# A change to a kernel

A Trainium2 kernel in raw Bass. Each change is traced through the code before it is run; then its result is given, and at the end why.

## The inputs

From the reference program:

~~~python
D_MODEL = 1024
BATCH = 1
SEQ = 256
DEPTH = 2
DEC_BATCH = 8
DEC_SEQ = 4
PAST_LEN = 2048
PAGE_SIZE = 128
N_A_LAYERS = DEPTH // 2
N_B_LAYERS = DEPTH - N_A_LAYERS
N_DENSE = (DEPTH + 1) // 2
N_MOE = DEPTH // 2
CONV_CH = D_MODEL
CONV_W = 31
HEAD_DIM = 64
N_HEADS = D_MODEL // HEAD_DIM
N_KV_HEADS = 4
GROUP = N_HEADS // N_KV_HEADS
WINDOW = 128
BLOCK = WINDOW
NUM_BUCKETS = 32
MAX_DISTANCE = 128
D_FF = 2816
N_EXPERTS = 8
TOP_K = 2
D_FF_EXPERT = 3584
EPS = 1e-6
kernel_name = 'yoco_conformer_swa_sink_moe_step'
_drawn_inputs = setup_inputs
def setup_inputs(seed: int = 0) -> dict:
    key = jax.random.key(seed)
    ks = iter(jax.random.split(key, 40))
    def nrm(shape, scale):
        return jax.random.normal(next(ks), shape, jnp.float32) * scale
    def gain(shape):
        return 1.0 + nrm(shape, 0.02)
    HD = N_HEADS * HEAD_DIM
    return {
        'x_prompt': nrm((BATCH, SEQ, D_MODEL), 1.0),
        'x_sample': nrm((DEC_BATCH, DEC_SEQ, D_MODEL), 1.0),
        'state_conv': nrm((N_A_LAYERS, DEC_BATCH, CONV_W - 1, CONV_CH), 0.5),
        'cache_k_win': nrm((DEC_BATCH, WINDOW, N_KV_HEADS, HEAD_DIM), 1.0),
        'cache_v_win': nrm((DEC_BATCH, WINDOW, N_KV_HEADS, HEAD_DIM), 1.0),
        'g_conv_norm': gain((N_A_LAYERS, D_MODEL)),
        'w_pw1': nrm((N_A_LAYERS, D_MODEL, 2 * CONV_CH), D_MODEL ** -0.5),
        'b_pw1': nrm((N_A_LAYERS, 2 * CONV_CH), 0.02),
        'w_dw': nrm((N_A_LAYERS, CONV_W, CONV_CH), CONV_W ** -0.5),
        'b_dw': nrm((N_A_LAYERS, CONV_CH), 0.02),
        'g_ln': gain((N_A_LAYERS, CONV_CH)),
        'b_ln': nrm((N_A_LAYERS, CONV_CH), 0.02),
        'w_pw2': nrm((N_A_LAYERS, CONV_CH, D_MODEL), CONV_CH ** -0.5),
        'b_pw2': nrm((N_A_LAYERS, D_MODEL), 0.02),
        'g_kv_norm': gain((D_MODEL,)),
        'w_kv': nrm((D_MODEL, 2 * N_KV_HEADS * HEAD_DIM), D_MODEL ** -0.5),
        'g_k_norm': gain((HEAD_DIM,)),
        'g_attn_norm': gain((N_B_LAYERS, D_MODEL)),
        'w_q': nrm((N_B_LAYERS, D_MODEL, HD), D_MODEL ** -0.5),
        'g_q_norm': gain((N_B_LAYERS, HEAD_DIM)),
        'sinks': nrm((N_B_LAYERS, N_HEADS), 1.0),
        'w_o': nrm((N_B_LAYERS, HD, D_MODEL), HD ** -0.5),
        'rel_bias': nrm((NUM_BUCKETS, N_HEADS), 0.5),
        'g_ffn_norm': gain((N_DENSE, D_MODEL)),
        'w_gate': nrm((N_DENSE, D_MODEL, D_FF), D_MODEL ** -0.5),
        'w_up': nrm((N_DENSE, D_MODEL, D_FF), D_MODEL ** -0.5),
        'w_down': nrm((N_DENSE, D_FF, D_MODEL), D_FF ** -0.5),
        'g_moe_norm': gain((N_MOE, D_MODEL)),
        'w_router': nrm((N_MOE, D_MODEL, N_EXPERTS), D_MODEL ** -0.5),
        'w_e_gate': nrm((N_MOE, N_EXPERTS, D_MODEL, D_FF_EXPERT), D_MODEL ** -0.5),
        'w_e_up': nrm((N_MOE, N_EXPERTS, D_MODEL, D_FF_EXPERT), D_MODEL ** -0.5),
        'w_e_down': nrm((N_MOE, N_EXPERTS, D_FF_EXPERT, D_MODEL), D_FF_EXPERT ** -0.5),
    }
def setup_inputs(seed=0):
    import zlib
    import numpy as np
    out = dict(_drawn_inputs(seed))
    spreads = {}
    factors = {'g_kv_norm': 8.09,
     'g_attn_norm': 27.073,
     'g_q_norm': 35.761,
     'sinks': 18.446,
     'g_ffn_norm': 3.633,
     'b_ln': 2.754,
     'g_moe_norm': 8.0}
    for name, (base, spread) in spreads.items():
        noise = np.random.default_rng([zlib.crc32(name.encode()), seed]).standard_normal(out[name].shape)
        drawn = base * np.exp(spread * noise) if base else spread * noise
        out[name] = __import__('jax').numpy.asarray(drawn.astype(out[name].dtype))
    for name, factor in factors.items():
        out[name] = (out[name] * factor).astype(out[name].dtype)
    return out
~~~

## The kernel

This version passes the check below. Parts that the changes do not touch are left out, as marked.

~~~python
from contextlib import ExitStack
import numpy as np
import concourse.bass as bass
from concourse import mybir
F32 = mybir.dt.float32
F32R = mybir.dt.float32r
I32 = mybir.dt.int32
ALU = mybir.AluOpType
ACT = mybir.ActivationFunctionType
AX = mybir.AxisListType
P = 128
D = 1024
KT_D = D // P
SEQ, NB, DS = 256, 8, 4
NS = NB * DS
T = SEQ + NS
TT = [(0, 128), (128, 128), (256, NS)]
CW = 31
HD, NH, NKV, GR = 64, 16, 4, 4
WIN = 128
# ... lines 21 to 30 left out
LAND, RING = 6, 4
RAW = 4
# ... lines 33 to 37 left out
PICKS_AT = 9
NOT_HERE = 4096.0
DVE_CHANNELS = [0, 2, 4, 6]
PE_CHANNELS = [1, 3, 5, 7]
# ... lines 42 to 47 stand in the diff
DOWN_UNITS = -(-KT_D * FH // BPU)
U_PW1 = 0
U_PW2 = U_PW1 + KT_D
U_GU = [U_PW2 + KT_D // 2, 0]
# ... lines 52 to 55 left out
U_V = U_K + 1
U_Q = U_V + 1
U_O = U_Q + KT_D // 2
DENSE = U_O + KT_D // 2
# ... lines 60 to 70 left out
for _name, _n in (("ident", P), ("mean_d", P), ("mean_head", P), ("ones", P), ("before", P),
                  ("iota", SLOTS), ("own_new", 4 * NS), ("tie", NE * NE), ("eps", 1)):
# ... lines 73 to 77 left out
def build(nc, io):
    with ExitStack() as ctx:
        def sb(name, shape, dt=F32, stack=ctx):
            return stack.enter_context(nc.sbuf_tensor(name, shape, dt))
        def sem(name):
            return ctx.enter_context(nc.semaphore(name))
        bank = [ctx.enter_context(nc.psum_tensor(f"bank{i}", [P, 512], F32)) for i in range(8)]
        STAT, MEAN = bank[7], bank[6]
        land = [sb(f"land{i}", [P, UNIT]) for i in range(LAND)]
        w_hi = [sb(f"w_hi{i}", [P, UNIT], F32R) for i in range(RING)]
        w_lo = [sb(f"w_lo{i}", [P, UNIT], F32R) for i in range(RING)]
# ... lines 89 to 94 left out
        sd, rr = stats[:, 0, :], stats[:, 1, :]
        raw = sb("raw", [P, RAW, T])
        g_q8 = sb("g_q8", [P, 1])
        phases = [0]
        def phase(*tensors):
            phases[0] += 1
            with ExitStack() as stack:
                return [sb(f"{n}_{phases[0]}", s, dt, stack) for n, s, dt in tensors]
        conv_mem = phase(("H_hi", [P, KT_D, T], F32R), ("H_lo", [P, KT_D, T], F32R),
                         ("gate_s", [P, 2, T], F32), ("Up", [P, KT_D, SEQ + CW - 1], F32),
                         ("Us", [P, KT_D, NB, DS + CW - 1], F32), ("C", [P, KT_D, T], F32),
                         ("win", [P, NB, DS, CW], F32), ("odd", [P, SEQ], F32), ("w_dw", [P, KT_D, CW], F32),
# ... lines 107 to 109 left out
        _, _, gate_f, A_hi, A_lo = phase(
            ("H_hi", [P, KT_D, T], F32R), ("H_lo", [P, KT_D, T], F32R), ("gate_f", [P, 2, T], F32),
            ("A_hi", [P, FH + 1, T], F32R), ("A_lo", [P, FH + 1, T], F32R))
        attn = [("H_hi", [P, KT_D, T], F32R), ("H_lo", [P, KT_D, T], F32R),
                ("Q", [P, KT_D, T], F32), ("K", [P, 2, T], F32), ("V", [P, 3, 256], F32),
                ("KC", [P, 2, NB, WIN + DS], F32), ("VC", [WIN, NB, 256], F32),
                ("small", [P, 2, 32], F32)]
        _, _, Q, K, V, KC, VC, small, G_hi, G_lo = phase(
            *attn, ("G_hi", [P, KT_D, T], F32R), ("G_lo", [P, KT_D, T], F32R))
        bias, S, pT, SS, bias_o = phase(
# ... lines 120 to 125 stand in the diff
        bias_n = small[:, 0, 28:28 + DS]
        r_tok = small[:, 1, 28:31]
        pTc = sq[:].rearrange("p a t -> p (a t)")[:, 0:512]
        pTn = stats[:].rearrange("p a t -> p (a t)")[0:NS, 0:512]
# ... lines 130 to 137 left out
        (d_hi0, d_hi1, d_lo0, d_lo1, oe_hi, oe_lo, pick, PT, tok, slot_row, back_row, empty_row, slot_gate, next_gate,
         slot_of, gate_of, lg, rt, cmp_, top, trips, xe_hi, xe_lo, xt, silu_g, he, _, heT_hi, heT_lo, y_tok1, y_tok2) = phase(
# ... lines 140 to 142 left out
        Hm, H_tok, zero_rows = phase(*moe, ("Hm", [P, KT_D, T], F32), ("H_tok", [P, 3, D], F32),
                                     ("zero_rows", [SLOTS, D], F32))[-3:]
        oe = phase(*moe[:4], ("oe", [SLOTS, D], F32))[-1]
# ... lines 146 to 150 left out
        def c(name):
            return con[:, CON[name][0]:CON[name][1]]
        ident = c("ident")
        router = vec[:, VEC["router"][0]:VEC["router"][1]].rearrange("p (k e) -> p k e", k=KT_D)
        landed = [sem(f"landed{i}") for i in range(LAND)]
        hi_done = sem("hi_done")
        split = sem("split")
        used = sem("used")
        d_hi_done = sem("d_hi_done")
        d_split = sem("d_split")
        d_used = sem("d_used")
        in_vec, in_con, in_rel, in_state = (sem(n) for n in ("in_vec", "in_con", "in_rel", "in_state"))
        in_x = [sem(f"in_x{i}") for i in range(4)]
        sq_first = [sem("sq_first_even"), sem("sq_first_odd")]
        sq_ready, sq_summed, sd_ready, rr_ready = (sem(n) for n in
                                                   ("sq_ready", "sq_summed", "sd_ready", "rr_ready"))
        sq_added = sem("sq_added")
        raw_ready, h_hi_ready = sem("raw_ready"), sem("h_hi_ready")
        h_ready = [sem("h_ready_even"), sem("h_ready_odd")]
        dve_seq = sem("dve_seq")
        rel_sum, rb_ready, rb_stored = sem("rel_sum"), sem("rb_ready"), sem("rb_stored")
        sig_ready, u_ready, up_zero = sem("sig_ready"), sem("u_ready"), sem("up_zero")
        diag_ready, diag_used, cp_ready = (sem(n) for n in ("diag_ready", "diag_used", "cp_ready"))
        in_dw, cs_ready = (sem(n) for n in ("in_dw", "cs_ready"))
        c_ready, mean_ready, xc_ready, ln_ready = (
            sem(n) for n in ("c_ready", "mean_ready", "xc_ready", "ln_ready"))
        pw2_done, x_conv = sem("pw2_done"), sem("x_conv")
        g_scaled, silu_ready, a_raw, a_hi_ready, a_ready = (
            sem(n) for n in ("g_scaled", "silu_ready", "a_raw", "a_hi_ready", "a_ready"))
        down_done, x_ffn = sem("down_done"), sem("x_ffn")
        kq_done, kq_sq, kq_ms, kq_sd, kq_ready = (
# ... lines 182 to 187 stand in the diff
            sem(n) for n in ("pT_done", "pT_ready", "pv_done", "o_hi_ready", "o_ready"))
        kq_copied = sem("kq_copied")
        qz_zero, kq_scaled, rt_done, rt_ready = (sem(n) for n in ("qz_zero", "kq_scaled", "rt_done", "rt_ready"))
        qz_ready, kc_ready, in_bias_s = sem("qz_ready"), sem("kc_ready"), sem("in_bias_s")
        wo_done, x_attn = sem("wo_done"), sem("x_attn")
        hm_ready, lg_done, lg_ready, htok_done, htok_ready, ex_ready, sel_ready, pos_done, route_ready = (
            sem(n) for n in ("hm_ready", "lg_done", "lg_ready", "htok_done", "htok_ready", "ex_ready",
                             "sel_ready", "pos_done", "route_ready"))
        h_stored, rt_inverse, htok_scaled, rows_placed, rows_ready, gates_ready, xt_ready, oe_hi_ready, zero_made, pick_zero, zero_stored, rows_seen, gate_kept = (
            sem(n) for n in ("h_stored", "rt_inverse", "htok_scaled", "rows_placed", "rows_ready", "gates_ready",
                             "xt_ready", "oe_hi_ready", "zero_made", "pick_zero",
                             "zero_stored", "rows_seen", "gate_kept"))
        P_ready, gathered, xe_hi_ready, xe_ready, PT_done, PT_ready = (
            sem(n) for n in ("P_ready", "gathered", "xe_hi_ready", "xe_ready", "PT_done", "PT_ready"))
        esilu_ready, he_ready, heT_done, heT_hi_ready, heT_ready = (
            sem(n) for n in ("esilu_ready", "he_ready", "heT_done", "heT_hi_ready", "heT_ready"))
        oe_ready, oe_lo_ready, y_done, y_added, y_placed, y_free, y_loaded, back_ready = (
            sem(n) for n in ("oe_ready", "oe_lo_ready", "y_done", "y_added", "y_placed", "y_free", "y_loaded", "back_ready"))
        stored, conv_stored, kv_stored = sem("stored"), sem("conv_stored"), sem("kv_stored")
        STEPS = [(0, 0), (0, 1), (1, 0), (1, 1), None, (2, 0), (2, 1), (3, 0), (3, 1)]
        TURNS = [0]
        for _step in STEPS:
            TURNS.append(TURNS[-1] + (2 if _step is None else _step[1] + 1))
        owner = [i for i in range(len(STEPS)) for _ in range(TURNS[i + 1] - TURNS[i])]
        OUT_STEPS = [i for i, _step in enumerate(STEPS) if _step is None or _step[0] % 2 == 1]
        FIRST_UNITS = [(0, 0), (0, 1), (1, 0), (1, 1)]
        def sample_out(rows, ng, i):
            return bank[6][rows, 256 * ng:256 * ng + 256].rearrange("p (b i g t) -> p i g b t", b=NB, i=2, g=GR)[:, i]
        def sample_rows(dst, rows, ng):
            return dst[rows, GR * ng:GR * ng + GR, SEQ:T].rearrange("p g (b t) -> p g b t", b=NB)
        def unit_read(n):
# ... lines 219 to 230 left out
            if n == U_K:
                return kq_done, 2
            if n == U_V:
                return v_done, 1
            if n < U_O:
                return kq_done, 2 + 2 * (n - U_Q) + 2
            return wo_done, 2 * (n - U_O) + 2
        USED_BEFORE = KT_D + 2 * (FH + DOWN_UNITS - 1)
        def added(q, k):
            return (KT_D - 2) * (q - 2) + k
        def square_home(q, k):
# ... lines 242 to 248 stand in the diff
                return P3[:, :, 0:w]
            return S[:, P_HOME[s], 0:GR * w].rearrange("p (g s) -> p g s", g=GR)
        def toeplitz(head, n_heads, rows, first, cols):
            per_head = P * RLEN
            return bass.AP(tensor=io["rel_rows"].tensor, offset=head * per_head + first,
                           ap=[[RLEN - 1, rows], [per_head, n_heads], [1, cols]])
# ... lines 255 to 258 left out
        def _(sp):
            for i in range(4):
                sp.dma_start(X[:, 2 * i:2 * i + 2, :], io["x"][:, 2 * i:2 * i + 2, :]).then_inc(in_x[i], 16)
            for n in range(DENSE):
# ... lines 263 to 268 left out
            def expert_pass(first_trip):
                with sp.Fori(0, NE) as e:
                    trip = sp.snap(first_trip + e)
                    for u in range(UPE):
                        ch, j = divmod(u, 3)
                        if u < LAND:
                            sp.wait_ge(split, DENSE - LAND + 1 + u)
                        if j < 2:
                            sp.wait_ge(split, trip * (2 * NCH) + (DENSE + 2 * (ch - 2) + j + 1))
                        else:
                            sp.wait_ge(d_split, trip * NCH + (ch + 1))
                        slot = (DENSE + u) % LAND
# ... lines 281 to 295 left out
        def _(pe):
# ... lines 297 to 317 left out
            def mean_of_sum(q):
# ... lines 319 to 321 left out
                pe.matmul(STAT[:, 0:T], c("mean_d"), sq[:, 1, :], start=False, stop=True).then_inc(sq_summed, 1)
# ... lines 323 to 394 left out
            for half in range(2):
# ... lines 396 to 412 left out
                for d in range(KT_D):
                    if KT_D * half + d >= 2:
                        pe.wait_ge(x_ffn, KT_D * half + d - 1)
                    for i in range(FH):
                        f = FH * half + i
                        unit, blk = divmod(FH * d + i, BPU)
# ... lines 419 to 428 left out
            for t in range(2):
# ... lines 430 to 433 left out
                last.then_inc(kq_done, 1)
                if t == 0:
                    mean_of_sum(3)
            def head_mean(i):
                pe.wait_ge(kq_sq, i + 1)
                if i >= 2:
                    pe.wait_ge(kq_sd, i - 1)
# ... lines 441 to 443 left out
            for i, (t0, nt) in enumerate(TT):
                for k in range(KT_D):
                    a = k * 256
                    last = mm3(bank[2 + i // 2][0:nt, 256 * (i % 2):256 * (i % 2) + 256],
                               H(k, t0, t0 + nt), (w_hi[U_V % RING][:, a:a + 256], w_lo[U_V % RING][:, a:a + 256]),
                               k == 0, k == KT_D - 1)
                if i < 2:
                    head_mean(i)
            last.then_inc(v_done, 1)
            pe.wait_ge(rr_ready, 4)
# ... lines 454 to 459 stand in the diff
                pe.wait_ge(kq_copied, t + 1 if t < 2 else max(2, t - 1))
                if t == 2:
                    pe.wait_ge(v_ready, 1)
                for k in range(KT_D):
                    if t == 0:
                        wait_h(4, k)
                    last = mm3(bank[t % 4][:, 0:T], wblock(n, KT_D * (t % 2) + k), G(k),
                               k == 0, k == KT_D - 1)
# ... lines 468 to 505 stand in the diff
                    for _ in range(FILL):
                        pe.matmul(bank[4][:, 0:256], ident, con[:, 0:256], start=True, stop=True)
                pe.wait_ge(pn_ready, s + 1)
                for m in range(TURNS[s], TURNS[s + 1]):
# ... lines 510 to 512 left out
                    for g in range(GR):
                        out = bank[4 + m % 2][:, P * g:P * g + P]
                        if STEPS[s] is None:
                            src = SS[:, g, 0:WIN] if kb == 0 else SS[:, g, WIN:WIN + NS]
                            last = pe.transpose(out if kb == 0 else out[0:NS, :], src, ident)
# ... lines 518 to 520 left out
            def attend(s):
                if STEPS[s] is None:
# ... lines 523 to 525 left out
                    for ng in range(2):
                        out = bank[6][:, 256 * ng:256 * ng + 256]
                        pe.matmul(out, V[0:NS, 2, P * ng:P * ng + P],
                                  pTn.rearrange("p (b n r) -> p b n r", b=NB, n=2)[:, :, ng, :], start=True, stop=False)
                        for b in range(NB):
                            a = 64 * b + 32 * ng
                            last = pe.matmul(out[:, 32 * b:32 * b + 32], VC[:, b, P * ng:P * ng + P],
                                             pTc[:, a:a + 32], start=False, stop=(b == NB - 1))
                    last.then_inc(pv_done, 1)
                    return
                n, b = STEPS[s]
# ... lines 537 to 539 left out
                for kb in range(b + 1):
                    m = TURNS[s] + kb
                    pe.wait_ge(pT_ready, m + 1)
                    last = pe.matmul(bank[6 + b][HD * i:HD * i + HD, :], V[:, kb, HD * n:HD * n + HD],
# ... lines 544 to 552 stand in the diff
                if s >= 1:
                    attend(s - 1)
                turn_probs(s)
            attend(len(STEPS) - 1)
            def squares_of(src):
                for i, (t0, nt) in enumerate(TT):
                    pe.matmul(STAT[0:nt, i:i + 1], src[:, t0:t0 + nt], c("mean_d")[:, 0:1], start=False, stop=False)
            def route_sums(k):
                pe.wait_ge(hm_ready, k + 1)
                if k == 0:
                    pe.wait_ge(pick_zero, 1)
                    pe.matmul(STAT[:, 0:32], ident, pick[:, 0, 0:32], start=True, stop=False)
# ... lines 565 to 569 left out
                for i, (t0, nt) in enumerate(TT):
                    last = pe.matmul(STAT[0:nt, 8 + NE * i:8 + NE * i + NE], Hm[:, k, t0:t0 + nt], router[:, k, :],
                                     start=False, stop=False)
                if k == KT_D - 1:
                    pe.matmul(STAT[:, 0:32], ident, pick[:, 0, 0:32], start=False, stop=True).then_inc(lg_done, 1)
# ... lines 575 to 582 left out
            for d in range(KT_D):
                n = U_O + d // 2
# ... lines 585 to 716 left out
        def _(act):
# ... lines 718 to 720 left out
            def hi_to(m):
                nonlocal n_hi
                while n_hi < min(m, DENSE):
                    n = n_hi
                    act.wait_ge(landed[n % LAND], 16 * (n // LAND + 1))
                    if n >= RING:
                        act.wait_ge(*unit_read(n - RING))
                    cols = DOWN_LAST * P if n in (U_DOWN[0] + DOWN_UNITS - 1, U_DOWN[1] + DOWN_UNITS - 1) else UNIT
                    act.copy(w_hi[n % RING][:, 0:cols], land[n % LAND][:, 0:cols]).then_inc(hi_done, 1)
                    n_hi += 1
            def square(q, src, k):
# ... lines 732 to 737 left out
                act.activation(dst, src[:, k, :], ACT.Square).then_inc(sq_ready, 1)
            def root(q):
                act.wait_ge(sq_summed, KT_D * (q + 1) if q < 2 else 2 * KT_D + q - 1)
                act.activation(sd[:], STAT[:, 0:T], ACT.Sqrt, bias=c("eps")).then_inc(sd_ready, 1)
            def h_hi(a, k, dst):
                m = h_number(a, k)
                act.wait_ge(raw_ready, m + 1)
                act.copy(dst[:, k, :], raw[:, m % RAW, :]).then_inc(h_hi_ready, 1)
# ... lines 746 to 762 left out
            def conv_out(m):
                act.wait_ge(diag_used, len(GROUPS) * (m + 1))
                act.activation(C[:, PE_CHANNELS[m], 0:SEQ], bank[4 + m % 2][:, 0:SEQ], ACT.Identity,
                               bias=v("b_dw", PE_CHANNELS[m])).then_inc(cp_ready, 1)
# ... lines 767 to 770 left out
            for j in range(KT_D):
# ... lines 772 to 775 left out
                act.activation(gate_s[:, j % 2, :], bank[2 * (j % 2) + 1][:, 0:T], ACT.Sigmoid,
                               bias=v("b_g", j)).then_inc(sig_ready, 1)
# ... lines 778 to 792 left out
            for k in range(KT_D):
# ... lines 794 to 796 left out
                act.activation(raw[:, m % RAW, :], C[:, k, :], ACT.Silu, bias=v("b_ln", k)).then_inc(raw_ready, 1)
# ... lines 798 to 804 left out
            hi_to(U_GU[0] + 3)
            root(2)
            hi_to(U_GU[0] + RING)
            act.wait_ge(conv_stored, 32)
            for half in range(2):
                for i in range(FH):
                    f = FH * half + i
                    hi_to(U_GU[half] + i + RING)
# ... lines 813 to 817 left out
                    act.copy(A_hi[:, f % (FH + 1), :], raw[:, f % RAW, :]).then_inc(a_hi_ready, 1)
                for d in range(KT_D):
                    hi_to(U_DOWN[half] + min(DOWN_UNITS, FH * d // BPU) + RING)
# ... lines 821 to 825 left out
                if half == 0:
                    hi_to(U_GU[1] + 3)
            root(3)
            act.dma_start(KC[:], io["kc"]).then_inc(in_kc, 16)
            act.dma_start(VC[:], io["vc"]).then_inc(in_vc, 16)
            hi_to(U_K + RING)
            def head_copy(i):
                act.wait_ge(kq_done, i + 1)
                act.copy(K[:, i, :] if i < 2 else Q[:, i - 2, :], bank[i if i < 2 else (i - 2) % 4][:, 0:T]).then_inc(kq_copied, 1)
            def head_square(i):
                src = K[:, i, :] if i < 2 else Q[:, i - 2, :]
                act.wait_ge(kq_scaled, i + 1)
                if i >= 2:
                    act.wait_ge(kq_ms, i - 1)
# ... lines 840 to 848 stand in the diff
            head_square(1)
            act.wait_ge(h_ready[0], 5 * KT_D // 2)
            act.wait_ge(h_ready[1], 5 * KT_D // 2)
            head_root(0)
# ... lines 853 to 855 left out
            act.copy(r_tok[0:NS, 2:3], bank[6][0:NS, 2:3]).then_inc(rt_ready, 1)
            act.wait_ge(rt_ready, 1)
            for i, (t0, nt) in enumerate(TT):
                last = act.activation(V[0:nt, i, :], bank[2 + i // 2][0:nt, 256 * (i % 2):256 * (i % 2) + 256],
# ... lines 860 to 865 stand in the diff
                    head_root(2 + t - 1)
# ... lines 867 to 875 stand in the diff
                act.wait_ge(nm_ready, s + 1)
                for g in range(GR):
                    if STEPS[s] is None:
                        part = SS[:, g, :]
                    else:
                        part = probs(s)[:, g, :]
# ... lines 882 to 891 stand in the diff
                    for ng in range(2):
                        for i in range(2):
                            rows = slice(HD * i, HD * i + HD)
                            last = act.copy(sample_rows(H_hi, rows, ng), sample_out(rows, ng, i))
                else:
                    n, b = STEPS[s]
                    ng = n // 2
# ... lines 899 to 905 stand in the diff
                    exps(s + 1)
                if s - 1 in OUT_STEPS:
                    o_hi(s - 1)
                for m in range(TURNS[s], TURNS[s + 1]):
                    act.wait_ge(pT_done, m + 1)
                    if m >= 2:
                        act.wait_ge(pv_done, owner[m - 2] + 1)
                    if STEPS[s] is not None:
                        act.copy(pT[:, m % 2, :], bank[4 + m % 2][:, :]).then_inc(pT_ready, 1)
                    elif m == TURNS[s]:
# ... lines 916 to 921 stand in the diff
                    for two in range(2):
                        for dst, first, cols in ((bias_c, P - 1, WIN), (bias_n, 2 * P - 1, DS)):
                            act.dma_start(dst[64 * two:64 * two + 64, :],
                                          bass.AP(tensor=io["rel_rows"].tensor, offset=first,
                                                  ap=[[per_head, NH], [RLEN - 1, DS], [1, cols]])).then_inc(in_bias_s, 16)
            o_hi(len(STEPS) - 1)
            def expert_hi(trip, ch, j):
                u = 3 * ch + j
                act.wait_ge(landed[(DENSE + u) % LAND], trip * (16 * UPE // LAND) + 16 * ((DENSE + u) // LAND + 1))
                if j < 2:
                    n = DENSE + 2 * ch + j
                    if n < DENSE + RING:
                        act.wait_ge(*unit_read(n - RING))
                    else:
                        act.wait_ge(used, trip * (2 * NCH) + USED_BEFORE + n - RING - DENSE + 1)
                    act.copy(w_hi[n % RING][:], land[(DENSE + u) % LAND][:]).then_inc(hi_done, 1)
                else:
                    act.wait_ge(d_used, trip * NCH + ch + 1)
                    act.copy(d_hi[ch % 2][:], land[(DENSE + u) % LAND][:]).then_inc(d_hi_done, 1)
# ... lines 941 to 960 left out
            act.activation(rt[:], STAT[:, 0:3], ACT.Sqrt, bias=c("eps")).then_inc(sd_ready, 1)
# ... lines 962 to 1025 left out
        def _(dve):
            count = [0]
            def seq(ins):
                count[0] += 1
                ins.then_inc(dve_seq, 1)
                dve.wait_ge(dve_seq, count[0])
            n_lo = 0
            def lo_to(m):
                nonlocal n_lo
                while n_lo < min(m, DENSE):
                    n = n_lo
                    cols = DOWN_LAST * P if n in (U_DOWN[0] + DOWN_UNITS - 1, U_DOWN[1] + DOWN_UNITS - 1) else UNIT
                    dve.wait_ge(hi_done, n + 1)
                    dve.tensor_tensor(w_lo[n % RING][:, 0:cols], land[n % LAND][:, 0:cols],
                                      w_hi[n % RING][:, 0:cols].bitcast(F32), ALU.subtract).then_inc(split, 1)
                    n_lo += 1
            def inverse_root(q):
                dve.wait_ge(sd_ready, q + 1)
                dve.reciprocal(rr[:], sd[:]).then_inc(rr_ready, 1)
# ... lines 1045 to 1050 left out
            def add_square(q, k):
# ... lines 1052 to 1054 left out
                dve.tensor_tensor(sq_sum[:], sq_sum[:], sq[:, k % 2, :], ALU.add).then_inc(sq_added, 1)
            def gained(a, gain, k):
                m = h_number(a, k)
                dve.wait_ge(h_ready[m % 2], m // 2 - 1)
                dve.tensor_scalar(raw[:, m % RAW, :], X[:, k, :], v(gain, k), None, ALU.mult).then_inc(raw_ready, 1)
# ... lines 1060 to 1082 left out
            def tap(j, w):
# ... lines 1084 to 1092 left out
                else:
                    dve.wait_ge(dve_seq, tap_done[w % 2])
                    ins = dve.scalar_tensor_tensor(out=acc, in0=x, scalar=w_dw[:, j, w:w + 1], in1=acc,
# ... lines 1096 to 1099 left out
                if w == CW - 1:
                    dve.wait_ge(dve_seq, count[0])
                    dve.tensor_tensor(C[:, j, 0:SEQ], C[:, j, 0:SEQ], odd[:], ALU.add).then_inc(c_ready, 1)
            def sample_conv(j):
# ... lines 1104 to 1111 left out
                dve.tensor_scalar(out, out, v("b_dw", j), None, ALU.add).then_inc(cs_ready, 1)
# ... lines 1113 to 1115 left out
            for j in range(KT_D):
# ... lines 1117 to 1123 left out
                dve.scalar_tensor_tensor(out=Up[:, j, CW - 1:CW - 1 + SEQ], in0=bank[2 * (j % 2)][:, 0:SEQ],
                                         scalar=v("b_a", j), in1=gate_s[:, j % 2, 0:SEQ],
                                         op0=ALU.add, op1=ALU.mult).then_inc(u_ready, 1)
# ... lines 1127 to 1152 left out
            for d in range(KT_D):
                dve.wait_ge(pw2_done, d + 1)
                dve.scalar_tensor_tensor(out=X[:, d, :], in0=bank[PW2_BANK[d]][:, 0:T], scalar=v("b_pw2", d),
                                         in1=X[:, d, :], op0=ALU.add, op1=ALU.add).then_inc(x_conv, 1)
# ... lines 1157 to 1168 left out
            for half in range(2):
                for i in range(FH):
# ... lines 1171 to 1176 left out
                    if i < FH - 1:
                        lo_to(U_GU[half] + i + RING)
# ... lines 1179 to 1184 left out
                    dve.tensor_tensor(raw[:, f % RAW, :], gate_f[:, f % 2, :], bank[2 * (f % 2) + 1][:, 0:T],
                                      ALU.mult).then_inc(a_raw, 1)
                for d in range(KT_D):
                    lo_to(U_DOWN[half] + min(DOWN_UNITS, FH * d // BPU) + RING)
# ... lines 1189 to 1191 left out
                    seq(dve.tensor_tensor(sd[:], bank[4 + d % 2][:, 0:T], rr[:], ALU.mult))
                    dve.tensor_tensor(X[:, d, :], sd[:], X[:, d, :], ALU.add).then_inc(x_ffn, 1)
# ... lines 1194 to 1203 left out
                if half == 0:
                    lo_to(U_GU[1] + 3)
            h_lo(4, KT_D - 1, G_hi, G_lo)
            inverse_root(3)
# ... lines 1208 to 1214 stand in the diff
            dve.wait_ge(h_ready[1], 5 * KT_D // 2)
            head_norm(0, K[:, 0, :], v("g_k"))
            head_norm(1, K[:, 1, :], v("g_k"))
            lo_to(U_V + RING)
            dve.wait_ge(in_kc, 16)
# ... lines 1220 to 1229 stand in the diff
                if STEPS[s] is None:
                    dve.wait_ge(in_bias_s, 64)
# ... lines 1232 to 1238 stand in the diff
                                                 bias_o[:, 2 * h:2 * h + 2].rearrange("p a b t -> p a (b t)"), ALU.add)
                    last.then_inc(s_ready, 1)
                    dve.wait_ge(s_ready, s + 1)
                    seq(dve.tensor_reduce(sm[:, 0:4], SS[:], AX.X, ALU.max))
                    seq(dve.tensor_scalar(sm[:, 0:4], sm[:, 0:4], v("sink_row"), None, ALU.max))
                    dve.tensor_scalar(sm[:, 4:8], sm[:, 0:4], -1.0, None, ALU.mult).then_inc(nm_ready, 1)
                    dve.wait_ge(nm_ready, s + 1)
                    dve.tensor_scalar(sm[:, 12:16], sm[:, 4:8], v("sink_row"), None, ALU.add).then_inc(es_arg, 1)
# ... lines 1247 to 1260 stand in the diff
                                      AX.X, ALU.max))
                seq(dve.tensor_tensor(sm[:, 0:4], sm[:, 0:4], v("sinks", GR * n, GR), ALU.max))
                dve.tensor_scalar(sm[:, 4:8], sm[:, 0:4], -1.0, None, ALU.mult).then_inc(nm_ready, 1)
                dve.tensor_tensor(sm[:, 12:16], v("sinks", GR * n, GR), sm[:, 0:4],
                                  ALU.subtract).then_inc(es_arg, 1)
            def normalise(s):
                sm = small[:, s % 2, :]
                dve.wait_ge(p_ready, s + 1)
                seq(dve.tensor_tensor(sm[:, 20:24], sm[:, 8:12], sm[:, 16:20], ALU.add))
                seq(dve.reciprocal(sm[:, 20:24], sm[:, 20:24]))
                for g in range(GR):
                    if STEPS[s] is None:
# ... lines 1273 to 1277 left out
            def o_lo(s):
                dve.wait_ge(o_hi_ready, OUT_STEPS.index(s) + 1)
                if STEPS[s] is None:
                    for ng in range(2):
                        for i in range(2):
                            rows = slice(HD * i, HD * i + HD)
                            last = dve.tensor_tensor(sample_rows(H_lo, rows, ng), sample_out(rows, ng, i),
                                                     sample_rows(H_hi, rows, ng).bitcast(F32), ALU.subtract)
                else:
                    n, b = STEPS[s]
                    ng = n // 2
                    last = dve.tensor_tensor(H_lo[:, GR * ng:GR * ng + GR, P * b:P * b + P],
                                             bank[6 + b][:, :].rearrange("p (g q) -> p g q", g=GR),
# ... lines 1291 to 1303 stand in the diff
            lo_to(DENSE)
            def expert_lo(trip, ch, j):
                n, slot = DENSE + 2 * ch + j, (DENSE + 3 * ch + j) % LAND
                dve.wait_ge(hi_done, trip * (2 * NCH) + n + 1)
                dve.tensor_tensor(w_lo[n % RING][:], land[slot][:], w_hi[n % RING][:].bitcast(F32),
# ... lines 1309 to 1313 left out
            seq(dve.tensor_reduce(top[:, 13:14], c("before"), AX.X, ALU.add))
            seq(dve.tensor_scalar(empty_row[:], top[:, 13:14], -1.0, float(T + P - 1), ALU.mult, ALU.add))
            for i, (t0, nt) in enumerate(TT):
                dve.tensor_scalar(tok[:, i, 0:1], top[:, 13:14], -1.0, float(t0 - 2 * T + P - 1), ALU.mult, ALU.add)
            for d in range(KT_D):
                dve.wait_ge(wo_done, d + 1)
                dve.tensor_tensor(X[:, d, :], bank[d % 4][:, 0:T], X[:, d, :], ALU.add).then_inc(x_attn, 1)
# ... lines 1321 to 1328 left out
            dve.reciprocal(rt[:], rt[:]).then_inc(rt_inverse, 1)
            dve.wait_ge(rt_inverse, 1)
            dve.wait_ge(lg_done, 1)
            seq(dve.tensor_tensor(LG, STAT[:, 8:8 + 3 * NE].rearrange("p (i e) -> p i e", i=3),
                                  rt[:].unsqueeze(2).to_broadcast([P, 3, NE]), ALU.mult))
            seq(dve.tensor_reduce(top[:, 0:3], LG, AX.X, ALU.max))
# ... lines 1335 to 1365 left out
            def slot_row_of(n, src):
                dve.wait_ge(rows_placed, n)
                dve.tensor_copy(next_gate[:], src[:, 1:2]).then_inc(gate_kept, 1)
                dve.tensor_scalar(slot_row[:], src[:, 0:1], 2.0 * T, empty_row[:, 0:1], ALU.add, ALU.min).then_inc(rows_ready, 1)
# ... lines 1370 to 1385 left out
            def add_back(k, src, done):
# ... lines 1387 to 1389 left out
                dve.tensor_tensor(X[:, k, :], src[:, 0:T], X[:, k, :], ALU.add).then_inc(y_added, 1)
# ... lines 1391 to 1460 left out
        def _(pool):
# ... lines 1462 to 1475 left out
            pool.dma_start(bass.AP(tensor=io["rel_rows"].tensor, offset=0,
                                   ap=[[per_head, NH], [RLEN, P], [1, RLEN]]),
                           rb[:].unsqueeze(1).to_broadcast([NH, P, RLEN])).then_inc(rb_stored, 16)
            pool.wait_ge(u_ready, KT_D)
            pool.dma_start(io["conv_p"], Up[:, :, SEQ:SEQ + CW - 1]).then_inc(conv_stored, 16)
# ... lines 1481 to 1488 left out
            pool.dma_start(io["v_s"][:, 0:WIN - DS, :].rearrange("b s n -> s b n"), io["vc"][DS:WIN, :, :]).then_inc(kv_stored, 16)
            pool.wait_ge(rr_ready, 4)
            for i in range(2 + KT_D):
                dst = K[:, i, :] if i < 2 else Q[:, i - 2, :]
                pool.wait_ge(kq_copied, i + 1)
                pool.tensor_tensor(dst, dst, rr[:], ALU.mult).then_inc(kq_scaled, 1)
            pool.wait_ge(kq_ready, 2 + KT_D)
            pool.memset(QZ, 0.0).then_inc(qz_zero, 1)
            pool.wait_ge(qz_zero, 1)
            for ng in range(2):
                for i in range(2):
                    rows = slice(HD * i, HD * i + HD)
# ... lines 1501 to 1503 left out
            last.then_inc(qz_ready, 1)
            pool.wait_ge(kc_ready, 1)
            pool.wait_ge(v_ready, 1)
            pool.dma_start(io["k_p"], K[:, :, P:2 * P]).then_inc(kv_stored, 16)
            pool.dma_start(io["k_s"], KC[:]).then_inc(kv_stored, 16)
            pool.dma_start(io["v_p"], V[:, 1, :]).then_inc(kv_stored, 16)
            pool.dma_start(bass.AP(tensor=io["v_s"].tensor, offset=(WIN - DS) * 256,
                                   ap=[[WIN * 256, NB], [256, DS], [1, 256]]), V[0:NS, 2, :]).then_inc(kv_stored, 16)
# ... lines 1512 to 1532 left out
            def add_rows(trip):
# ... lines 1534 to 1536 left out
                pool.indirect_dma_start(y_rows[:, :], bass.IndirectOffsetOnAxis(ap=back_row[:, 0:1], axis=0), oe[:], None,
                                        compute_op=ALU.add).then_inc(y_placed, 16)
# ... lines 1539 to 1551 left out
def _constants():
# ... lines 1553 to 1563 left out
    pair, seq_of_col = np.arange(4)[None, :, None], (np.arange(NS) // DS)[None, None, :]
# ... lines 1565 to 1605 left out
    for half in range(2):
# ... lines 1607 to 1651 left out
~~~

## The check

Each version is built for the chip and then run in the instruction-level simulator with its race detector on. The run must end, and the outputs must be finite and agree with the reference within bounds. A version can fail by a data race, a semaphore race, a deadlock, NaN or inf, wrong values, a read of memory that it has not written, or a refusal by the build. The simulator fills memory that was never written with NaN and refuses most reads of bytes that still belong to an earlier tile. The race detector takes semaphore waits and drains, with what follows from them, as order. Queue order serves between TensorE's matmuls and transposes, except in the row-tile case below; on another engine it does not order a compute instruction's write after an earlier compute instruction's read, whatever the distance. It also counts as data races, when nothing orders them, two engines on one PSUM bank and 32-partition quadrant, reads included; two matmuls from different row tiles of one tiling mode into one bank and quadrant; and two Pool instructions in which different Q7 cores both read or both write the same 16 partitions, the cores being counted from each operand's start partition. A wait on an engine's compute instruction covers its earlier compute instructions. Most reads of SBUF or PSUM bytes last written under another tensor's name are refused, padding included.

## Change 1, to the kernel above

~~~diff
--- before.py
+++ after.py
@@ -42,6 +42,7 @@
 CONV_BEHIND = {3: 0, 5: 1, 7: 2}
 TAPS_BEHIND = [9, 3, 3, 33, 3, 33, 3]
 TAPS = 8
+FIRST_SCORES_AT = 5
 FILL = 5
 PW2_BANK = [0, 1, 2, 3, 4, 5, 2, 3]
 GROUPS = [range(a, min(a + TAPS, CW)) for a in range(0, CW, TAPS)]
@@ -120,6 +121,7 @@
             *attn, ("bias", [P, 2, GR, 2 * P], F32), ("S", [P, 2, GR * 2 * P], F32),
             ("pT", [P, 2, 512], F32), ("SS", [P, 4, WIN + NS], F32), ("bias_o", [P, 4, NB, DS], F32))[8:]
         P3 = phase(("H_hi", [P, KT_D, T], F32R), ("heads_done", [P, GR, T], F32), ("P3", [P, GR, T], F32))[2]
+        bias_first = phase(("heads_done", [P, GR, T], F32), ("bias_first", [P, GR, T], F32))[1][:, :, 0:2 * P]
         raw_flat = raw[:].rearrange("p a t -> p (a t)")
         QZ = raw_flat[:, 0:16 * 64].rearrange("p (n b r) -> p n b r", n=2, b=NB)
         bias_c = raw_flat[:, 1024:1024 + WIN]
@@ -182,6 +184,7 @@
             sem(n) for n in ("kq_done", "kq_sq", "kq_ms", "kq_sd", "kq_ready"))
         v_done, v_ready, in_kc, in_vc = sem("v_done"), sem("v_ready"), sem("in_kc"), sem("in_vc")
         in_bias = [sem("in_bias0"), sem("in_bias1")]
+        in_bias_first = sem("in_bias_first")
         sc_done, s_ready, nm_ready, es_arg, p_ready, pn_ready = (
             sem(n) for n in ("sc_done", "s_ready", "nm_ready", "es_arg", "p_ready", "pn_ready"))
         pT_done, pT_ready, pv_done, o_hi_ready, o_ready = (
@@ -242,7 +245,13 @@
             return raw[:, k % 4, :] if q == 1 and k % 4 >= 2 else sq[:, k % 2, :]
         def h_number(a, k):
             return KT_D * a + k if a < 3 else 3 * KT_D + 2 * k + (a - 3)
-        P_HOME = [0, 1, 2, 0, None, 1, 2, 0, 1]
+        P_HOME = [2, 0, 1, 2, None, 0, 1, 2, 0]
+        def score_bank(s, h):
+            return STAT if s == 0 else bank[2 * ((s + 1) % 2) + h]
+        def bias_of(n):
+            return bias_first if n == 0 else bias[:, n % 2]
+        def root_home(i):
+            return sd[:] if i == 1 + KT_D else raw[:, 2 + i % 2, :]
         def probs(s):
             w = (STEPS[s][1] + 1) * P
             if P_HOME[s] == 2:
@@ -454,6 +463,37 @@
             for i, (t0, nt) in enumerate(TT):
                 last = pe.matmul(bank[6][0:nt, i:i + 1], rr[:, t0:t0 + nt], c("mean_head")[:, 0:1], start=True, stop=True)
             last.then_inc(rt_done, 1)
+            def scores(s):
+                if s >= 2:
+                    pe.wait_ge(s_ready, s - 1)
+                if s == 4:
+                    pe.wait_ge(kq_ready, 2 + KT_D)
+                if STEPS[s] is None:
+                    pe.wait_ge(qz_ready, 1)
+                    for b in range(NB):
+                        pair, half = divmod(b, 2)
+                        at = (WIN + NS) * (pair % 2)
+                        out = score_bank(s, pair // 2)[64 * half:64 * half + 64, :]
+                        for ng in range(2):
+                            pe.matmul(out[:, at:at + WIN], QZ[:, ng, b, :], KC[:, ng, b, 0:WIN],
+                                      start=(ng == 0), stop=(ng == 1))
+                        for ng in range(2):
+                            last = pe.matmul(out[:, at + WIN:at + WIN + NS], QZ[:, ng, b, :], K[:, ng, SEQ:T],
+                                             start=(ng == 0), stop=(ng == 1))
+                    last.then_inc(sc_done, 1)
+                    return
+                n, b = STEPS[s]
+                ng, i = divmod(n, 2)
+                rows = slice(HD * i, HD * i + HD)
+                for g in range(GR):
+                    q = Q[rows, GR * ng + g, P * b:P * b + P]
+                    if b == 0:
+                        last = pe.matmul(score_bank(s, 0)[:, P * g:P * g + P], q, K[rows, ng, 0:P],
+                                         start=True, stop=True)
+                    else:
+                        last = pe.matmul(score_bank(s, g // 2)[:, 2 * P * (g % 2):2 * P * (g % 2) + 2 * P],
+                                         q, K[rows, ng, 0:2 * P], start=True, stop=True)
+                last.then_inc(sc_done, 1)
             for t in range(KT_D):
                 n = U_Q + t // 2
                 pe.wait_ge(split, n + 1)
@@ -468,38 +508,12 @@
                 last.then_inc(kq_done, 1)
                 if t >= 1:
                     head_mean(2 + t - 1)
+                if t == FIRST_SCORES_AT:
+                    pe.wait_ge(kq_ready, 2 + GR)
+                    scores(0)
+            pe.wait_ge(kq_copied, 2 + 6)
+            scores(1)
             head_mean(2 + KT_D - 1)
-            def scores(s):
-                if s >= 2:
-                    pe.wait_ge(s_ready, s - 1)
-                if s == 4:
-                    pe.wait_ge(kq_ready, 2 + KT_D)
-                if STEPS[s] is None:
-                    pe.wait_ge(qz_ready, 1)
-                    for b in range(NB):
-                        pair, half = divmod(b, 2)
-                        at = (WIN + NS) * (pair % 2)
-                        out = bank[2 * (s % 2) + pair // 2][64 * half:64 * half + 64, :]
-                        for ng in range(2):
-                            pe.matmul(out[:, at:at + WIN], QZ[:, ng, b, :], KC[:, ng, b, 0:WIN],
-                                      start=(ng == 0), stop=(ng == 1))
-                        for ng in range(2):
-                            last = pe.matmul(out[:, at + WIN:at + WIN + NS], QZ[:, ng, b, :], K[:, ng, SEQ:T],
-                                             start=(ng == 0), stop=(ng == 1))
-                    last.then_inc(sc_done, 1)
-                    return
-                n, b = STEPS[s]
-                ng, i = divmod(n, 2)
-                rows = slice(HD * i, HD * i + HD)
-                for g in range(GR):
-                    q = Q[rows, GR * ng + g, P * b:P * b + P]
-                    if b == 0:
-                        last = pe.matmul(bank[2 * (s % 2)][:, P * g:P * g + P], q, K[rows, ng, 0:P],
-                                         start=True, stop=True)
-                    else:
-                        last = pe.matmul(bank[2 * (s % 2) + g // 2][:, 2 * P * (g % 2):2 * P * (g % 2) + 2 * P],
-                                         q, K[rows, ng, 0:2 * P], start=True, stop=True)
-                last.then_inc(sc_done, 1)
             def turn_probs(s):
                 if s == 0:
                     pe.wait_ge(kq_sd, 2 + KT_D)
@@ -544,9 +558,6 @@
                                      pT[:, m % 2, :], start=(kb == 0), stop=(kb == b))
                 last.then_inc(pv_done, 1)
             pe.wait_ge(kq_copied, 2 + KT_D)
-            pe.wait_ge(kq_ready, 2 + GR)
-            scores(0)
-            scores(1)
             for s in range(len(STEPS)):
                 if s + 2 < len(STEPS):
                     scores(s + 2)
@@ -840,9 +851,9 @@
                 act.activation(sq[:, i % 2, :], src, ACT.Square).then_inc(kq_sq, 1)
             def head_root(i):
                 act.wait_ge(kq_ms, i + 1)
-                if i >= 2:
+                if 2 <= i < 1 + KT_D:
                     act.wait_ge(kq_ready, i - 1)
-                act.activation(raw[:, 2 + i % 2, :], bank[4 + i % 2][:, 0:T], ACT.Sqrt, bias=c("eps")).then_inc(kq_sd, 1)
+                act.activation(root_home(i), bank[4 + i % 2][:, 0:T], ACT.Sqrt, bias=c("eps")).then_inc(kq_sd, 1)
             head_copy(0)
             head_copy(1)
             head_square(0)
@@ -860,6 +871,9 @@
                                       ACT.Identity, scale=r_tok[0:nt, i:i + 1])
             last.then_inc(v_ready, 1)
             hi_to(U_V + RING)
+            act.wait_ge(v_done, 1)
+            act.wait_ge(rb_stored, 16)
+            act.dma_start(bias_first, toeplitz(0, GR, P, P - 1, 2 * P)).then_inc(in_bias_first, 16)
             for t in range(KT_D):
                 head_copy(2 + t)
                 if t >= 1:
@@ -867,9 +881,9 @@
                 head_square(2 + t)
                 if t < KT_D - 2:
                     hi_to(U_Q + t // 2 + RING)
-            act.wait_ge(rb_stored, 16)
-            for n in range(2):
-                act.dma_start(bias[:, n], toeplitz(GR * n, GR, P, P - 1, 2 * P)).then_inc(in_bias[n], 16)
+            act.wait_ge(kq_done, 2 + KT_D)
+            for n in (1, 2):
+                act.dma_start(bias_of(n), toeplitz(GR * n, GR, P, P - 1, 2 * P)).then_inc(in_bias[n % 2], 16)
             head_root(2 + KT_D - 1)
             def exps(s):
                 sm = small[:, s % 2, :]
@@ -882,10 +896,9 @@
                     act.activation(part, part, ACT.Exp, bias=sm[:, 4 + g:5 + g], accum_out=sm[:, 8 + g:9 + g])
                 act.wait_ge(es_arg, s + 1)
                 act.activation(sm[:, 16:20], sm[:, 12:16], ACT.Exp).then_inc(p_ready, 1)
-                if STEPS[s] in ((0, 1), (1, 1)):
-                    n = STEPS[s][0]
+                if STEPS[s] == (1, 1):
                     act.wait_ge(s_ready, s + 1)
-                    act.dma_start(bias[:, n], toeplitz(GR * (n + 2), GR, P, P - 1, 2 * P)).then_inc(in_bias[n], 16)
+                    act.dma_start(bias_of(3), toeplitz(GR * 3, GR, P, P - 1, 2 * P)).then_inc(in_bias[1], 16)
             def o_hi(s):
                 act.wait_ge(pv_done, s + 1)
                 if STEPS[s] is None:
@@ -899,7 +912,6 @@
                     last = act.copy(H_hi[:, GR * ng:GR * ng + GR, P * b:P * b + P],
                                     bank[6 + b][:, :].rearrange("p (g q) -> p g q", g=GR))
                 last.then_inc(o_hi_ready, 1)
-            hi_to(DENSE)
             exps(0)
             for s in range(len(STEPS)):
                 if s + 1 < len(STEPS):
@@ -916,6 +928,8 @@
                         act.copy(pTc, bank[4 + m % 2][:, :]).then_inc(pT_ready, 1)
                     else:
                         act.copy(pTn, bank[4 + m % 2][0:NS, :]).then_inc(pT_ready, 1)
+                if s in (1, 2):
+                    hi_to(U_O + s + 2)
                 if s == 0:
                     act.wait_ge(kq_ready, 2 + KT_D)
                     per_head = P * RLEN
@@ -1208,7 +1222,7 @@
             lo_to(U_K + RING)
             def head_norm(i, out, gain):
                 dve.wait_ge(kq_sd, i + 1)
-                seq(dve.reciprocal(raw[:, i % 2, :], raw[:, 2 + i % 2, :]))
+                seq(dve.reciprocal(raw[:, i % 2, :], root_home(i)))
                 dve.scalar_tensor_tensor(out=out, in0=out, scalar=gain, in1=raw[:, i % 2, :],
                                          op0=ALU.mult, op1=ALU.mult).then_inc(kq_ready, 1)
             dve.wait_ge(h_ready[0], 5 * KT_D // 2)
@@ -1220,10 +1234,6 @@
             dve.wait_ge(kq_ready, 2)
             dve.tensor_copy(KC[:, :, :, WIN:WIN + DS],
                             K[:, :, SEQ:T].rearrange("p n (b t) -> p n b t", b=NB)).then_inc(kc_ready, 1)
-            for t in range(KT_D - 1):
-                head_norm(2 + t, Q[:, t, :], g_q8[:])
-                if t < KT_D - 2:
-                    lo_to(U_Q + t // 2 + RING)
             def soft_args(s):
                 sm = small[:, s % 2, :]
                 dve.wait_ge(sc_done, s + 1)
@@ -1232,7 +1242,7 @@
                     own = c("own_new").rearrange("p (a b t) -> p a b t", a=4, b=NB)
                     seq(dve.tensor_tensor(bias_o[:], own, bias_n.unsqueeze(1).unsqueeze(1).to_broadcast([P, 4, NB, DS]), ALU.add))
                     for h in range(2):
-                        src = bank[2 * (s % 2) + h][:, 0:2 * (WIN + NS)].rearrange("p (a s) -> p a s", a=2)
+                        src = score_bank(s, h)[:, 0:2 * (WIN + NS)].rearrange("p (a s) -> p a s", a=2)
                         dve.tensor_tensor(SS[:, 2 * h:2 * h + 2, 0:WIN], src[:, :, 0:WIN],
                                           bias_c.unsqueeze(1).to_broadcast([P, 2, WIN]), ALU.add)
                         last = dve.tensor_tensor(SS[:, 2 * h:2 * h + 2, WIN:WIN + NS], src[:, :, WIN:WIN + NS],
@@ -1247,14 +1257,17 @@
                     return
                 n, b = STEPS[s]
                 w = (b + 1) * P
-                dve.wait_ge(in_bias[n % 2], 16 * (n // 2 + 1))
+                if n == 0:
+                    dve.wait_ge(in_bias_first, 16)
+                else:
+                    dve.wait_ge(in_bias[n % 2], 16 if n < 3 else 32)
                 if P_HOME[s] in P_HOME[:s]:
                     dve.wait_ge(pT_done, TURNS[max(q for q in range(s) if P_HOME[q] == P_HOME[s]) + 1])
                 for h in range(b + 1):
                     gs = GR // (b + 1)
                     last = dve.tensor_tensor(probs(s)[:, gs * h:gs * h + gs, :],
-                                             bank[2 * (s % 2) + h][:, :].rearrange("p (g s) -> p g s", g=gs),
-                                             bias[:, n % 2, gs * h:gs * h + gs, 2 * P - w:2 * P], ALU.add)
+                                             score_bank(s, h)[:, :].rearrange("p (g s) -> p g s", g=gs),
+                                             bias_of(n)[:, gs * h:gs * h + gs, 2 * P - w:2 * P], ALU.add)
                 last.then_inc(s_ready, 1)
                 dve.wait_ge(s_ready, s + 1)
                 seq(dve.tensor_reduce(sm[:, 0:4], probs(s),
@@ -1291,13 +1304,22 @@
                                              H_hi[:, GR * ng:GR * ng + GR, P * b:P * b + P].bitcast(F32),
                                              ALU.subtract)
                 last.then_inc(o_ready, 1)
-            soft_args(0)
+            for t in range(KT_D - 1):
+                head_norm(2 + t, Q[:, t, :], g_q8[:])
+                if t == FIRST_SCORES_AT - 2:
+                    dve.wait_ge(v_done, 1)
+                    soft_args(0)
+            dve.wait_ge(kq_done, 2 + KT_D)
             for s in range(len(STEPS)):
                 if s + 1 < len(STEPS):
                     soft_args(s + 1)
                 normalise(s)
-                if s == 0:
+                if s == 1:
                     head_norm(2 + KT_D - 1, Q[:, KT_D - 1, :], g_q8[:])
+                if s == 5:
+                    lo_to(U_O + 1)
+                if s == 8:
+                    lo_to(U_O + 2)
                 if s - 1 in OUT_STEPS:
                     o_lo(s - 1)
             o_lo(len(STEPS) - 1)
~~~

### Trace

1. The hunks in the diff's order.
   - Constants: adds `FIRST_SCORES_AT = 5`.
   - Memory: adds `bias_first`, a view of 4 x T columns placed after a `heads_done` spacer of 4 x T; it adds the semaphore `in_bias_first`.
   - Helpers: `P_HOME` becomes `[2, 0, 1, 2, None, 0, 1, 2, 0]`. New are `score_bank` (STAT for step 0, the parity of banks 0-3 flipped for the rest), `bias_of`, and `root_home` (`sd` for i = 9).
   - PE: `scores` moves above the Q loop. `scores(0)` runs at t = 5, and `scores(1)` after the loop behind `kq_copied` 8.
   - ACT roots: `head_root` writes `root_home(i)` and drops the `kq_ready` wait for i = 9.
   - ACT bias: the `bias_first` load waits for `v_done` and `rb_stored`. The loads for groups 1 and 2 follow `kq_done` 10, and the load for group 3 follows step (1, 1).
   - ACT weights: `hi_to(DENSE)` is removed, and `hi_to(U_O + s + 2)` is added at s = 1, 2.
   - DVE first part: `head_norm` reads `root_home`. The loop of `head_norm(2 + t, ...)` with `lo_to(U_Q + t // 2 + RING)` is removed from its old place.
   - DVE second part: `soft_args` uses the new bank and bias helpers. The loop reappears later without `lo_to`, with `soft_args(0)` inside at t = 3. Then come `dve.wait_ge(kq_done, 2 + KT_D)`, `head_norm(9)` at s = 1, and `lo_to` at s = 5 and 8.

2. `bias_first` memory. H_hi begins the phase at 8 x T columns, so `bias_first` lies on its blocks 4 to 7. The last readers of H_hi before the load are the K and V matmuls. Can the DMA overwrite them? ACT issues it after `act.wait_ge(v_done, 1)`, and that increment sits on the last V matmul. DVE reads the bytes only after `dve.wait_ge(in_bias_first, 16)`, which is the full count that the Trainium skill page on DMA requires. The later overwrite by `o_hi` for n >= 2 comes long after steps 0 and 1. This one closes.

3. Step 0 probabilities go to P3 (`P_HOME[0] == 2`), which lies 16 x T minus 4 x T columns in, the upper half of H_lo. The DVE write stands behind `dve.wait_ge(v_done, 1)`, so the V matmuls have finished with H_lo. Home 2 is not in an empty `P_HOME[:0]`, so no further wait is needed. Closed.

4. STAT for `scores(0)`. Bank 7 last served the summed squares. Its reader is `root(3)`, and PE passes `pe.wait_ge(rr_ready, 4)` before the Q loop, which follows `sd_ready` 4. The next writer of bank 7 is attend of a b = 1 step, behind `pT_ready`, which follows the softmax of step 0. Closed.

5. First trips of the Q loop with weights. The PE line is `pe.wait_ge(split, n + 1)` with n = U_Q + t // 2:
   - t = 0, 1 need `split` U_Q + 1.
   - t = 2, 3 need U_Q + 2.
   - t = 4, 5 need U_Q + 3.
   - t = 6, 7 need U_Q + 4.

   In the dense part `split` rises by one for each unit in `lo_to`, on DVE. `lo_to(m)` runs `while n_lo < min(m, DENSE)`, so it leaves `split` at m.

6. How far has DVE come when the Q work starts? The lines before it are `lo_to(U_K + RING)`, two head norms, `lo_to(U_V + RING)`, the `in_kc` and `kq_ready` waits and the KC copy. With U_V = U_K + 1, U_Q = U_V + 1 and RING = 4, the last call gives m = U_V + 4 = U_Q + 3. Units up to U_Q + 2 are split, and `split` stands at U_Q + 3. That serves t = 0 to 5 only.
   Before the change, the loop's t = 0 call `lo_to(U_Q + 0 + 4)` split U_Q + 3 and brought `split` to U_Q + 4.

7. Could an earlier left-out line have split U_Q + 3 already? Its `w_hi` slot is that of U_Q - 1 = U_V. ACT copies it only after `unit_read(U_V)`, which is `v_done`, and its last Q-prefetch call before the loop is `hi_to(U_V + RING)`, again U_Q + 3. The high part of U_Q + 3 is made in ACT's t = 0 trip, by `hi_to(U_Q + t // 2 + RING)`, which needs `kq_scaled` 3. `lo_to` waits for `hi_done` n + 1. A DVE wait for it ahead of head norms 0 and 1 would block `kq_ready` and the DVE stream itself in the passing code, so an earlier split is excluded.

8. Where does the new DVE stream call `lo_to` next? The first call is `if s == 5: lo_to(U_O + 1)`, inside the step loop. That loop stands behind seven head norms and `dve.wait_ge(kq_done, 2 + KT_D)`. Neither `head_norm` nor the printed body of `soft_args` has a `lo_to`. Does anything still let PE reach t = 6?

9. Running the middle trips.
   - ACT at t = 4 does `head_copy(6)` and `head_root(5)`, the latter behind `kq_ready` 4, then `head_square(6)`.
   - DVE finishes `head_norm(5)` at its t = 3, so `kq_ready` is 6 and `soft_args(0)` waits for `sc_done` 1.
   - PE at t = 5 needs `split` U_Q + 3 (met) and `kq_copied` max(2, 4) = 4 (met), and issues `head_mean(6)`. It then waits for `kq_ready` 2 + 4 = 6 (met) and issues `scores(0)`.

   So the early score step itself completes, and DVE goes on to t = 4, `head_norm(6)`. Its root is made in ACT's t = 5 trip, after `head_copy(7)` at `kq_done` 8. That is also met.

10. Trip t = 6. PE waits for `split` >= U_Q + 4 while the value is U_Q + 3, so `kq_done` stays at 8. ACT's t = 6 trip begins with `head_copy(8)`, which waits for `kq_done` 9, so `head_root(7)` behind it is not issued. DVE at t = 5 calls `head_norm(7)`, which waits for `kq_sd` 8, while only roots 0 to 6 exist (`kq_sd` 7). DVE therefore never reaches the `kq_done` wait, let alone the `lo_to` at s = 5.
    The cycle is PE on DVE's split, ACT on PE's `kq_done`, and DVE on ACT's `kq_sd`.

11. Can another engine raise `split`? Some Pool lines are left out, but DVE's counter `n_lo` visits every dense unit in turn. A second producer would make the counts of `split` disagree with the unit numbers in the passing version, where PE waits for exactly n + 1. The printed `lo_to` is the producer for this unit. SP only waits on `split`.

12. Remaining places, briefly.
    - The ACT high parts: the t = 4 call reaches U_Q + 6 = U_O + 2, and s = 1, 2 reach U_O + 3 and U_O + 4 = DENSE. That count agrees.
    - `root_home(9)` in `sd` lies past the stop.
    - The flipped bank parity puts step 1 on banks 0 and 1. PE's wait for `kq_copied` 8 covers head copies up to Q index 5, including indices 4 and 5, the last copies from banks 0 and 1. That read-before-write order holds.

13. Ranking. The early accesses of steps 2 to 4 close by their waits. The missing split of unit U_Q + 3 is certain on every schedule, since no timing changes the semaphore counts. It is met in the Q projection, before the later changes can matter. The forecast is a hang with PE waiting at t = 6 for `split` U_Q + 4.

Verdict before the run: it deadlocks (chance of passing: 2 in 100).

### Result

The version deadlocked.

~~~text
DeadlockException: Deadlock detected!
simulate(): machine quiescent with 17 timeline(s) still parked — deadlock:
  core 0 I-4087: parked on SemWait { wait: SyncWait { sync_type: semaphore, id: 107, ant_name: Some("split"), wait_mode: sem_ge_imm, wait_value: Some(52), wait_reg: None }, receive_overhead_ns: 12 }
  core 0 I-6236: parked on SemWait { wait: SyncWait { sync_type: semaphore, id: 156, ant_name: Some("kq_done"), wait_mode: sem_ge_imm, wait_value: Some(9), wait_reg: None }, receive_overhead_ns: 8 }
  core 0 I-7734: parked on SemWait { wait: SyncWait { sync_type: semaphore, id: 159, ant_name: Some("kq_sd"), wait_mode: sem_ge_imm, wait_value: Some(8), wait_reg: None }, receive_overhead_ns: 7 }
  core 0 I-8592: parked on SemWait { wait: SyncWait { sync_type: semaphore, id: 179, ant_name: Some("kq_copied"), wait_mode: sem_ge_imm, wait_value: Some(9), wait_reg: None }, receive_overhead_ns: 35 }
[cut]
~~~

## Trying a fix

Step 10 found this cycle: `split` 52 is PE's wait for U_Q + 4, `kq_done` 9 ACT's `head_copy(8)`, and `kq_sd` 8 DVE's `head_norm(7)`. The fourth wait, `kq_copied` 9, is Pool's; the rest is cut. The moved loop must split unit U_Q + 3.

~~~diff
--- before.py
+++ after.py
@@ -1307,4 +1307,6 @@
             for t in range(KT_D - 1):
                 head_norm(2 + t, Q[:, t, :], g_q8[:])
+                if t == 0:
+                    lo_to(U_Q + RING)
                 if t == FIRST_SCORES_AT - 2:
                     dve.wait_ge(v_done, 1)
~~~

`head_norm(2)` needs the root of ACT's t = 1 trip, and ACT makes the high part of U_Q + 3 in its t = 0 trip, so the restored call cannot block. It brings `split` to U_Q + 4 for t = 6 and 7. The calls at s = 5 and 8 then split U_O and U_O + 1, and `lo_to(DENSE)` the rest. The remaining risk is a race in the early steps that the deadlock hid; their printed waits close. Chance of passing: 80 in 100.

The patched version passed the check.

The pass confirms the forecast: the deadlock is gone, and no hidden race or second fault showed in the simulator; the patched version was not run on a chip. The patch cures the fault by making the missing split. It gives up no part of the early scores: one weight unit's split stays between the head norms, where it stood before the change, and the later splits stay deferred.

## Why change 1 failed

A wait for at least a count is met only if the increments already made, with those that can still run, reach that count. Before the change, the t = 0 call of `lo_to(U_Q + t // 2 + RING)` in DVE's head-norm loop made the split that PE's last two Q trips need. A chip would hang too (not run); the Trainium skill's page on debugging hangs lists unsatisfiable semaphore waits as a cause.

The trace in hindsight. The trace's verdict was right. Steps 6, 8 and 10 decided it: `split` stops at U_Q + 3, no further `lo_to` comes before the step loop, and PE, ACT and DVE close the cycle. Steps 7 and 11 argued about left-out lines, that no earlier or second producer splits unit U_Q + 3; PE's parked wait settles that none did. One reason in step 7 was too strong: by the printed lines ACT's t = 0 trip needs no `kq_ready`, so a DVE wait for that high part placed after `h_lo(4, KT_D - 1, G_hi, G_lo)` and just ahead of head norms 0 and 1 would hold them up, not block them for good. Step 1 gave the view `bias_first` too many columns: the slice `[:, :, 0:2 * P]` keeps 2 x P of the T columns in each of its four blocks, and the verdict did not turn on it. Step 12 left the `sd` root of `head_norm(9)` unexamined; the patched version with the same lines passed the check, which settles it for the simulator only.

To carry over. When a loop that also feeds another engine's counter is moved or thinned, list each increment the removed call made, and check that every wait that counted on it can still be met by increments that do not themselves stand behind that wait.
